# A change to a kernel

A Trainium2 kernel in raw Bass for eight cores. Each change is traced through the code before it is run; then its result is given, and at the end why.

## The inputs

From the reference program:

~~~python
D_MODEL = 1024
BATCH = 8
SEQ = 2048
DEPTH = 2
DEC_BATCH = 128
DEC_SEQ = 1
PAST_LEN = 16384
PAGE_SIZE = 128
N_EVEN = (DEPTH + 1) // 2
N_ODD = DEPTH // 2
D_POOL = D_MODEL // 2
POOL_WINDOWS = (2, 4, 8, 16)
N_POOL_GROUPS = len(POOL_WINDOWS)
POOL_GROUP = D_POOL // N_POOL_GROUPS
POOL_HIST = max(POOL_WINDOWS) - 1
D_CONV = D_MODEL // 2
CONV_WIDTH = 3
CONV_HIST = CONV_WIDTH - 1
D_IN_EVEN = D_POOL + 3 * D_CONV
D_MIX_EVEN = D_POOL + D_CONV
D_GATE = D_MODEL
CHUNK = 128
N_SG_HEADS = 8
SG_HEAD = D_GATE // N_SG_HEADS
D_FF = -(-8 * D_MODEL // (3 * 256)) * 256
EPS = 1e-6
kernel_name = "hybrid_pool_shortconv_chunkgmlp_decode_step"
def setup_inputs(seed: int = 0) -> dict:
    key = jax.random.key(seed)
    ks = jax.random.split(key, 24)
    nrm = lambda k, shape, s: jax.random.normal(k, shape, jnp.float32) * s
    return {
        "x_prompt": nrm(ks[0], (BATCH, SEQ, D_MODEL), 1.0),
        "x_sample": nrm(ks[1], (DEC_BATCH, DEC_SEQ, D_MODEL), 1.0),
        "state_pool": nrm(ks[2], (N_EVEN, DEC_BATCH, POOL_HIST, D_POOL), 1.0),
        "state_conv": nrm(ks[3], (N_EVEN, DEC_BATCH, CONV_HIST, D_CONV), 1.0),
        "norm_mix": 1.0 + nrm(ks[4], (DEPTH, D_MODEL), 0.05),
        "norm_ffn": 1.0 + nrm(ks[5], (DEPTH, D_MODEL), 0.05),
        "norm_final": 1.0 + nrm(ks[6], (D_MODEL,), 0.05),
        "w_in_even": nrm(ks[7], (N_EVEN, D_MODEL, D_IN_EVEN), D_MODEL ** -0.5),
        "w_pool": nrm(ks[8], (N_EVEN, N_POOL_GROUPS, POOL_GROUP, POOL_GROUP), POOL_GROUP ** -0.5),
        "pool_scale": 1.0 + nrm(ks[9], (N_EVEN, D_POOL), 0.1),
        "conv_w": nrm(ks[10], (N_EVEN, CONV_WIDTH, D_CONV), CONV_WIDTH ** -0.5),
        "w_out_even": nrm(ks[11], (N_EVEN, D_MIX_EVEN, D_MODEL), D_MIX_EVEN ** -0.5),
        "w_in_odd": nrm(ks[12], (N_ODD, D_MODEL, 2 * D_GATE), D_MODEL ** -0.5),
        "norm_sg": 1.0 + nrm(ks[13], (N_ODD, D_GATE), 0.05),
        "w_s": nrm(ks[14], (N_ODD, N_SG_HEADS, CHUNK, CHUNK), CHUNK ** -0.5),
        "b_s": 1.0 + nrm(ks[15], (N_ODD, N_SG_HEADS, CHUNK), 0.1),
        "w_out_odd": nrm(ks[16], (N_ODD, D_GATE, D_MODEL), D_GATE ** -0.5),
        "ffn_w_gate": nrm(ks[17], (DEPTH, D_MODEL, D_FF), D_MODEL ** -0.5),
        "ffn_w_up": nrm(ks[18], (DEPTH, D_MODEL, D_FF), D_MODEL ** -0.5),
        "ffn_w_down": nrm(ks[19], (DEPTH, D_FF, D_MODEL), D_FF ** -0.5),
    }
~~~

## The kernel

This version passes the check below. Parts that the changes do not touch are left out, as marked.

~~~python
import contextlib
import numpy as np
import concourse.bass as bass
import concourse.mybir as mybir
from concourse.bass_utils import run_bass_kernel_spmd
F32 = mybir.dt.float32
BF16 = mybir.dt.bfloat16
ALU = mybir.AluOpType
AF = mybir.ActivationFunctionType
AX = mybir.AxisListType
NCORES = 8
D = 1024
KC = 8
SEQ = 2048
NS = 16
T = SEQ + NS
DFF = 2816
NJ = DFF // 128
EPS = 1e-6
WINS = (2, 4, 8, 16)
W = 344
NT = 6
PL = W - NS
TU = ((0, 512), (512, 512), (1024, 512), (1536, 256), (1792, 272))
NB = 17
WSLOT = 4096
NWSLOT = 3
GROUPS = ((8, 8, 6), (6, 8, 8))
def prompt_width(n):
    return PL if n == NT - 1 else W
def ffn_groups(l):
    gs, j = [], 0
    for n in GROUPS[l]:
        gs.append(list(range(j, j + n)))
        j += n
    return gs
def dn_parts(chunks):
    half = (len(chunks) + 1) // 2
    return [chunks[:half], chunks[half:]]
# ... lines 40 to 47 left out
    def ffn(l):
        for g, chunks in enumerate(ffn_groups(l)):
            for jj in range(chunks[0] // 2, chunks[-1] // 2 + 1):
                plan.append((f"gu{l}_{jj}", 2 * KC * 256))
            for i, part in enumerate(dn_parts(chunks)):
                plan.append((f"dn{l}_{g}_{i}", len(part) * 1024))
# ... lines 54 to 67 left out
def _kmajor(w):
    C = w.shape[1]
    return w.reshape(KC, 128, C).transpose(1, 0, 2)
def pack_weights(inp):
    plan, offs, tot = weight_plan()
    out = np.empty((128, tot), np.float32)
    def put(name, arr):
        o, n = offs[name]
        a = np.ascontiguousarray(arr).reshape(128, -1)
        assert a.shape[1] == n, (name, a.shape, n)
        out[:, o:o + n] = a
# ... lines 79 to 89 left out
    for l in range(2):
        wg, wu, wd = inp["ffn_w_gate"][l], inp["ffn_w_up"][l], inp["ffn_w_down"][l]
        for jj in range(NJ // 2):
            g_ = _kmajor(wg[:, jj * 256:(jj + 1) * 256])
            u_ = _kmajor(wu[:, jj * 256:(jj + 1) * 256])
            put(f"gu{l}_{jj}", np.stack([g_, u_], axis=1))
        for g, chunks in enumerate(ffn_groups(l)):
            for i, part in enumerate(dn_parts(chunks)):
                r0, nch = part[0] * 128, len(part)
# ... lines 99 to 108 left out
VC_NMIX = 0
VC_NFFN = 16
VC_NFIN = 32
VC_PSCALE = 40
VC_CONVW = 44
NVEC = 56
def pack_vecs(inp):
    v = np.empty((128, NVEC), np.float32)
    def cols(a):
        return a.reshape(-1, 128).T
    v[:, VC_NMIX:VC_NMIX + 16] = cols(inp["norm_mix"].reshape(-1))
    v[:, VC_NFFN:VC_NFFN + 16] = cols(inp["norm_ffn"].reshape(-1))
    v[:, VC_NFIN:VC_NFIN + 8] = cols(inp["norm_final"])
    v[:, VC_PSCALE:VC_PSCALE + 4] = cols(inp["pool_scale"][0])
    v[:, VC_CONVW:VC_CONVW + 12] = cols(inp["conv_w"][0].reshape(-1))
    return v
class Mark:
    counted = False
    def __init__(self, sem):
        self.sem = sem
        self.value = {}
        self.n = 0
    def inc(self, *key):
        self.n += 1
        assert self.value.setdefault(key, self.n) == self.n, key
        return self.sem, 1
    def at(self, *key):
        return self.sem, self.value[key] if Mark.counted else 1
class Walk:
    def wait_ge(self, *a, **k):
        return self
    then_inc = matmul = activation = tensor_tensor = scalar_tensor_tensor = wait_ge
    tensor_scalar = tensor_reduce = tensor_copy = memset = affine_select = dma_start = wait_ge
def build_program():
    plan, offs, WTOT = weight_plan()
    nc = bass.Bass("TRN2", target_bir_lowering=False)
    def din(name, shape):
        return nc.dram_tensor(name, list(shape), F32, kind="ExternalInput").ap()
    def dout(name, shape):
        return nc.dram_tensor(name, list(shape), F32, kind="ExternalOutput").ap()
# ... lines 149 to 165 left out
    with contextlib.ExitStack() as st:
        def sb(name, n, dt, parts=128):
            return st.enter_context(nc.sbuf_tensor(name, [parts, n], dt))[:]
        def sem(name):
            return st.enter_context(nc.semaphore(name))
# ... lines 171 to 173 left out
        R1 = sb("R1", 8704, F32)
        ring = [sb(f"wring{i}", WSLOT, BF16) for i in range(NWSLOT)]
        Z = sb("Z", 3840, F32)
# ... lines 177 to 191 left out
        banks = [st.enter_context(nc.psum_tensor(f"bank{i}", [128, 512], F32))[:] for i in range(8)]
        epsc, nhalf = small[:, 33:34], small[:, 32:33]
        def xs(c, n):
            return x[:, (n * KC + c) * W:(n * KC + c + 1) * W]
        def hs(k, c0, w):
            return h[:, k * T + c0:k * T + c0 + w]
        def ms(s, c0, w):
            return mix[:, s * T + c0:s * T + c0 + w]
        def vec(i):
            return vecs[:, i:i + 1]
        P = [R1[:, g * (16 + T):(g + 1) * (16 + T)] for g in range(4)]
# ... lines 203 to 205 left out
        Zb = Z.bitcast(BF16)
# ... lines 207 to 217 left out
        sqtot = [Zb[:, 3440 + i * W:3440 + (i + 1) * W] for i in range(2)]
        gbuf = [Z[:, 2064 + i * 512:2064 + (i + 1) * 512] for i in range(2)]
        rsb = [Z[:, 3088 + i * W:3088 + (i + 1) * W] for i in range(2)]
        gv = mix[:, 1 * T:1 * T + 2048].bitcast(F32)
        vt2 = [mix[:, (2 + i) * T:(2 + i) * T + 2048].bitcast(F32) for i in range(2)]
        junk = mix[:, 0:1024]
        bsr = Z[:, 0:1024]
        vout = Z[0:16, 1024:2048]
        vN = R1.bitcast(BF16)
        SPECIAL = {"v_1": mix[:, 6 * T:6 * T + WSLOT], "u_0": mix[:, 4 * T:4 * T + WSLOT]}
# ... lines 228 to 231 left out
        load_of = {name: sum(slot_of[p] == slot_of[name] for p in ringed[:i + 1]) for i, name in enumerate(ringed)}
        def wt(name):
            if name in SPECIAL:
                return SPECIAL[name]
            return ring[slot_of[name]][:, 0:offs[name][1]]
        def landed(name):
            if name in SPECIAL:
                return s_own[name], 16
            return s_ring[slot_of[name]], 16 * load_of[name]
        s_x = [sem(f"x{n}_landed") for n in range(NT + 1)]
        s_in = {k: sem(f"{k}_landed") for k in ("vecs", "invc", "hp", "hc", "ws00", "wpool", "wsT", "gv", "bs")}
        s_store = {k: sem(f"{k}_stored") for k in ("ps", "pp", "conv", "v", "y")}
        mm = Mark(sem("product_done"))
        sqa, root, pcopy = Mark(sem("squares_by_act")), Mark(sem("root_made")), Mark(sem("p_copied"))
        conva, pooled, statea = Mark(sem("conv_by_act")), Mark(sem("pooled_scaled")), Mark(sem("states_by_act"))
        silu, gelv, gelu, pres = (Mark(sem("silu_done")), Mark(sem("v_by_act")), Mark(sem("u_gelu_done")),
                                  Mark(sem("last_x_times_gain")))
        sqv, scaled, convv, diff = (Mark(sem("squares_by_dve")), Mark(sem("h_scaled")), Mark(sem("conv_by_dve")),
                                    Mark(sem("pool_diff_done")))
        xacc, prod, vnorm, biased, gated, setv = (Mark(sem("x_added")), Mark(sem("gate_times_up")), Mark(sem("v_by_dve")),
                                                  Mark(sem("bias_added")), Mark(sem("gated")), Mark(sem("setup_by_dve")))
        sqp, psum, setp, vpow, fin = (Mark(sem("squares_by_pool")), Mark(sem("pool_sum_done")), Mark(sem("setup_by_pool")),
                                      Mark(sem("v_root_done")), Mark(sem("y_by_pool")))
        marks = (mm, sqa, root, pcopy, conva, pooled, statea, silu, gelv, gelu, pres, sqv, scaled, convv, diff,
                 xacc, prod, vnorm, biased, gated, setv, sqp, psum, setp, vpow, fin)
        FREED = {"p": (pcopy, "p"), "bx": (convv, "y"), "bc": (convv, "cc"), "bb": (convv, "bb"), "pm": (pooled, "pm"),
                 "n": (scaled, "n"), "x": (xacc, "x"), "g": (silu, "g"), "up": (prod, "up"), "v": (gelv, "v"),
                 "u": (gelu, "u"), "gm": (gated, "gm")}
        bank_of = {}
        turn = {"held": {}, "i": 0, "n": 0}
        def bank(*key):
            return banks[bank_of.get(key, 0)]
        UNITS = [(g, k) for k in range(NT) for g in (3, 2, 1, 0)]
# ... lines 265 to 277 left out
        def lag_units(it):
            return [it - 3] if it >= 3 else []
        def has_norm(stage):
            return stage in ("o0", "d0", "o1", "d1")
        def side_of(n):
            return () if n < 3 else (1, 4) if n < NT - 1 else (1, 4, 6)
        GCOL = {"s0": VC_NMIX, "o0": VC_NFFN, "d0": VC_NMIX + 8, "o1": VC_NFFN + 8}
        def tensor(E):
            turn["held"], turn["i"], turn["n"] = {}, 0, 0
            def open_bank(*key, nb=8, own=False):
                if own:
                    b = 6 + turn["n"] % 2
                    turn["n"] += 1
                else:
                    b = turn["i"] % nb
                    turn["i"] += 1
                old = turn["held"].get(b)
                if old:
                    by, what = FREED[old[0]]
                    E.wait_ge(*by.at(what, *old[1:]))
                turn["held"][b] = key
                bank_of[key] = b
                return banks[b]
            def chain(bk, w, pairs, *key):
                for i, (a, b) in enumerate(pairs):
                    ins = E.matmul(bk[:, 0:w], lhsT=a, rhs=b, start=(i == 0), stop=(i == len(pairs) - 1))
                ins.then_inc(*mm.inc(*key))
            def cols(Wt, c, stride, nk=KC):
                return [Wt[:, k * stride + c:k * stride + c + 128] for k in range(nk)]
            def ones_product(stage, n, own=True):
                bk = open_bank("n", stage, n, own=own)
                if stage == "s0":
                    E.wait_ge(*sqa.at(stage, n, 6))
                    E.wait_ge(*(sqv if n == 0 else sqp).at(stage, n, 7))
                    chain(bk, W, [(ones, s) for s in sq0], "n", stage, n)
                elif stage == "d1" and n == NT - 1:
                    E.wait_ge(*sqa.at(stage, n, 7))
                    E.wait_ge(*sqp.at(stage, n, 5))
                    i = (n * KC) % 6
                    chain(bk, W, [(ones, sqtot[n % 2]), (ones, sqone[(n * KC + 6) % 6]), (ones, sqone[(n * KC + 7) % 6])],
                          "n", stage, n)
                else:
                    E.wait_ge(*sqp.at(stage, n, 7))
                    chain(bk, W, [(ones, sqtot[n % 2])], "n", stage, n)
            def pool_product(un, nb=8):
                g, k = UNITS[un]
                bk = open_bank("pm", un, nb=nb)
                E.wait_ge(*diff.at(un))
                chain(bk, W, [(wpool[:, g * 128:(g + 1) * 128], ms(g, k * W, W))], "pm", un)
# ... lines 327 to 355 left out
            def out_proj(stage, prefix):
                left = [21, 22, 23] if stage == "o0" else []
                for n in range(NT):
                    for m in range(KC):
# ... lines 360 to 363 left out
                        if n == 0 and m % 4 == 0:
                            E.wait_ge(*landed(f"{prefix}_{m // 4}"))
                        if n == 0 and m == 0:
                            if stage == "o0":
                                E.wait_ge(*convv.at("bb", 3, NT - 1))
                                E.wait_ge(*pooled.at("pm", 20))
                            else:
                                E.wait_ge(*gated.at("gm", 7, 4))
                        if n == NT - 1 and m == 0 and stage == "o0":
                            E.wait_ge(*pooled.at("pm", 23))
                        chain(bk, W, [(l_, ms(k, n * W, W)) for k, l_ in enumerate(cols(Wt, (m % 4) * 128, 512))],
                              "x", stage, n, m)
                        if left:
                            pool_product(left.pop(0), nb=6)
            def ffn(l, before):
                late = 0
                for g, chunks in enumerate(ffn_groups(l)):
                    for jj in range(chunks[0] // 2, chunks[-1] // 2 + 1):
                        Wt = wt(f"gu{l}_{jj}")
                        for n in range(NT):
                            for ch in range(2):
                                for i, part in enumerate(("g", "up")):
                                    bk = open_bank(part, l, jj, n, ch, nb=6)
                                    if n == 0 and ch == 0 and i == 0:
                                        E.wait_ge(*landed(f"gu{l}_{jj}"))
                                    if g == 0 and jj == 0 and ch == 0 and i == 0:
                                        E.wait_ge(*scaled.at("n", before, n))
                                    chain(bk, W, [(Wt[:, i * 2048 + k * 256 + ch * 128:i * 2048 + k * 256 + ch * 128 + 128],
                                                   hs(k, n * W, W)) for k in range(KC)], part, l, jj, n, ch)
                                late += 1
                                if late == 3:
                                    ones_product(before, NT - 1)
                    tail = g == len(GROUPS[l]) - 1
                    stage = f"d{l}" if tail else f"d{l}_{g}"
                    parts = dn_parts(chunks)
                    for n in range(NT):
                        for m in range(KC):
                            if tail and n and m == (4 if l else 6):
                                ones_product(stage, n - 1)
                            bk = open_bank("x", stage, n, m, nb=6)
                            if n == 0 and m == 0:
                                E.wait_ge(*landed(f"dn{l}_{g}_0"))
                                E.wait_ge(*landed(f"dn{l}_{g}_1"))
                                E.wait_ge(*prod.at("up", l, chunks[-1] // 2, NT - 1, 1))
                            pairs = []
                            for i, part in enumerate(parts):
                                Wt = wt(f"dn{l}_{g}_{i}")
                                for o, c in enumerate(part):
                                    pairs.append((Wt[:, o * 1024 + m * 128:o * 1024 + (m + 1) * 128],
                                                  ms(c - chunks[0], n * W, W)))
                            chain(bk, W, pairs, "x", stage, n, m)
            out_proj("o0", "out0")
            ffn(0, "o0")
            for i in range(NB):
                nt = 128 if i < 16 else NS
                for hf in range(2):
                    bk = open_bank("v", i, hf, nb=6)
                    if i == 0:
                        E.wait_ge(*landed(f"v_{hf}"))
                    if i == 1 and hf == 0:
                        ones_product("d0", NT - 1)
# ... lines 425 to 457 left out
        def scalar(E):
            def squares0(n):
                if n >= 1:
                    E.wait_ge(*mm.at("n", "s0", n - 1))
                E.wait_ge(s_x[n], 16)
                for c in (0, 1, 3, 4, 6):
                    if n == 0 and c == 4:
                        E.wait_ge(s_x[NT], 16)
                    E.activation(out=sq0[c], in_=xs(c, n), func=AF.Square).then_inc(*sqa.inc("s0", n, c))
            def make_root(stage, n, to=None):
                bk = bank("n", stage, n)[:, 0:W]
                E.wait_ge(*mm.at("n", stage, n))
                E.activation(out=bk, in_=bk, func=AF.Ln, bias=epsc).then_inc(*root.inc("ln", stage, n))
                E.wait_ge(*root.at("ln", stage, n))
                E.activation(out=bk if to is None else to, in_=bk, func=AF.Exp,
                             scale=-0.5).then_inc(*root.inc("n", stage, n))
            def pool_scale(un):
                g, k = UNITS[un]
                E.wait_ge(*mm.at("pm", un))
                E.activation(out=ms(g, k * W, W), in_=bank("pm", un)[:, 0:W], func=AF.Copy,
                             scale=vec(VC_PSCALE + g)).then_inc(*pooled.inc("pm", un))
            def square(stage, n, m):
                s = n * KC + m
                if s >= 6:
                    o = s - 6
                    on, om = o // KC, o % KC
                    if stage == "d1" and on == NT - 1 and om >= 6:
                        E.wait_ge(*mm.at("n", stage, on))
                    else:
                        E.wait_ge(*sqp.at(stage, on, om if om else 1))
                E.wait_ge(*xacc.at("x", stage, n, m))
                E.activation(out=sqone[s % 6], in_=xs(m, n), func=AF.Square).then_inc(*sqa.inc(stage, n, m))
# ... lines 490 to 493 left out
            for what, a, b in first_stage():
# ... lines 495 to 503 left out
                else:
# ... lines 505 to 534 left out
                    else:
# ... lines 536 to 541 left out
                        E.activation(out=hsg[:, :, 2:3],
                                     in_=cc[:, PL + 2:PL + 18].rearrange("p (s o) -> p s o", o=1),
                                     func=AF.Copy).then_inc(*conva.inc("hc", j, n))
                    for un in lag_units(it):
                        pool_scale(un)
                    it += 1
            def x_squares(stage, hold=6):
                left = [21, 22, 23] if stage == "o0" else []
                for n in range(NT):
                    for m in range(KC):
                        if n and m == hold:
                            make_root(stage, n - 1, rsb[(n - 1) % 2] if stage == "d1" and side_of(n - 1) else None)
                        square(stage, n, m)
                        if stage == "d1" and m in side_of(n):
                            E.wait_ge(*sqa.at(stage, n, m))
                            E.activation(out=xs(m, n), in_=xs(m, n), func=AF.Copy,
                                         scale=vec(VC_NFIN + m)).then_inc(*pres.inc(n, m))
                        if left:
                            pool_scale(left.pop(0))
            def ffn(l, before):
                late = i = 0
                for g, chunks in enumerate(ffn_groups(l)):
                    for jj in range(chunks[0] // 2, chunks[-1] // 2 + 1):
                        for n in range(NT):
                            for ch in range(2):
                                if i >= 2:
                                    E.wait_ge(*prod.at(l, i - 2))
                                E.wait_ge(*mm.at("g", l, jj, n, ch))
                                E.activation(out=gbuf[i % 2][:, 0:W], in_=bank("g", l, jj, n, ch)[:, 0:W],
                                             func=AF.Silu).then_inc(*silu.inc("g", l, jj, n, ch))
                                i += 1
                                late += 1
                                if late == 3:
                                    make_root(before, NT - 1)
                x_squares(f"d{l}", 4 if l else 6)
            x_squares("o0")
            ffn(0, "o0")
            for i in range(NB):
# ... lines 580 to 585 left out
                for hf in range(2):
                    E.wait_ge(*mm.at("v", i, hf))
                    E.activation(out=vt[:, hf * 512:(hf + 1) * 512], in_=bank("v", i, hf)[0:nt, :],
                                 func=AF.Gelu).then_inc(*gelv.inc("v", i, hf))
                E.wait_ge(*gelv.at("v", i, 1))
                if i:
                    E.wait_ge(*vnorm.at("ms", i - 1))
                E.activation(out=junk[0:nt], in_=vt, func=AF.Square,
                             accum_out=ssv[0:nt, i:i + 1]).then_inc(*gelv.inc("ss", i))
# ... lines 595 to 613 left out
        def vector(E):
            def scale(stage, n, c):
                if c == 0:
                    E.wait_ge(*root.at("n", stage, n))
                ins = E.scalar_tensor_tensor(out=hs(c, n * W, W), in0=xs(c, n), scalar=vec(GCOL[stage] + c),
                                             in1=bank("n", stage, n)[:, 0:W], op0=ALU.mult, op1=ALU.mult)
                ins.then_inc(*(scaled.inc("n", stage, n) if c == KC - 1 else scaled.inc(stage, n, c)))
            def finish(n, c):
                if c in side_of(n):
                    return
                if c == 0:
                    E.wait_ge(*root.at("n", "d1", n))
                r = rsb[n % 2] if side_of(n) else bank("n", "d1", n)[:, 0:W]
                E.scalar_tensor_tensor(out=xs(c, n), in0=xs(c, n), scalar=vec(VC_NFIN + c), in1=r, op0=ALU.mult,
                                       op1=ALU.mult).then_inc(*(scaled.inc("n", "d1", n) if c == KC - 1
                                                                else scaled.inc("y", n, c)))
            def pool_diff(un):
                g, k = UNITS[un]
                wdw, c0, pw = WINS[g], k * W, prompt_width(k)
                S = prb[un % 2]
# ... lines 634 to 703 left out
            def add_x(stage, n, m):
                E.wait_ge(*mm.at("x", stage, n, m))
                E.tensor_tensor(out=xs(m, n), in0=bank("x", stage, n, m)[:, 0:W], in1=xs(m, n),
                                op=ALU.add).then_inc(*xacc.inc("x", stage, n, m))
            def x_tiles(stage, hold=6):
                todo = []
                for n in range(NT):
                    for m in range(KC):
                        if n and m == hold:
                            todo += [(n - 1, c) for c in range(KC)]
                        add_x(stage, n, m)
                        if m != hold:
                            for (t, c) in todo[:2]:
                                finish(t, c) if stage == "d1" else scale(stage, t, c)
                            del todo[:2]
                return todo
            def ffn(l, before, todo):
                late = i = 0
                for g, chunks in enumerate(ffn_groups(l)):
                    for jj in range(chunks[0] // 2, chunks[-1] // 2 + 1):
                        for n in range(NT):
                            for ch in range(2):
                                E.wait_ge(*mm.at("up", l, jj, n, ch))
                                E.wait_ge(*silu.at("g", l, jj, n, ch))
                                E.tensor_tensor(out=ms(2 * jj + ch - chunks[0], n * W, W),
                                                in0=bank("up", l, jj, n, ch)[:, 0:W], in1=gbuf[i % 2][:, 0:W],
                                                op=ALU.mult).then_inc(*prod.inc("up", l, jj, n, ch))
                                prod.value[l, i] = prod.n
                                i += 1
                                late += 1
                                for t, c in todo[:3]:
                                    scale(before, t, c)
                                del todo[:3]
                                if late == 3:
                                    todo += [(NT - 1, c) for c in range(KC)]
                    tail = g == len(GROUPS[l]) - 1
                    if tail:
                        todo = x_tiles(f"d{l}", 4 if l else 6)
                    else:
                        for n in range(NT):
                            for m in range(KC):
                                add_x(f"d{l}_{g}", n, m)
                    if l == 0 and g == 0:
                        E.wait_ge(s_in["ws00"], 16)
                        E.wait_ge(*setp.at("ident"))
                        for hh in range(8):
                            E.tensor_scalar(out=diag[:, hh * 16:(hh + 1) * 16], in0=ident16, scalar1=ws00[:, hh:hh + 1],
                                            scalar2=None, op0=ALU.mult).then_inc(*setv.inc("diag" if hh == 7 else f"diag{hh}"))
                return todo
            todo = x_tiles("o0")
# ... lines 754 to 794 left out
            todo = x_tiles("o1")
# ... lines 796 to 798 left out
        def gpsimd(E):
            def load(name):
                o, n = offs[name]
                E.dma_start(out=wt(name), in_=d_w[:, o:o + n]).then_inc(landed(name)[0], 16)
# ... lines 803 to 863 left out
            def x_sums(stage):
                for n in range(NT):
                    last = 5 if stage == "d1" and n == NT - 1 else 7
                    acc = sqacc[n % 2]
                    for m in range(1, last + 1):
                        s = n * KC + m
                        E.wait_ge(*sqa.at(stage, n, m))
                        if m > 1:
                            E.wait_ge(*sqp.at(stage, n, m - 1))
                        E.tensor_tensor(out=sqtot[n % 2] if m == last else acc, in0=sqone[(s - 1) % 6] if m == 1 else acc,
                                        in1=sqone[s % 6], op=ALU.add).then_inc(*sqp.inc(stage, n, m))
            def y_sides(n):
                for c in side_of(n):
                    E.wait_ge(*root.at("n", "d1", n))
                    E.wait_ge(*pres.at(n, c))
                    E.tensor_tensor(out=xs(c, n), in0=xs(c, n), in1=rsb[n % 2], op=ALU.mult).then_inc(*fin.inc(n, c))
            ring_ahead = ringed.index("gu0_1")
            def ring_next(*after):
                if ring_at[0] < len(ringed):
                    E.wait_ge(*mm.at(*after))
                    load(ringed[ring_at[0]])
                    ring_at[0] += 1
            ring_at = [ring_ahead]
            def ffn(l):
                for g, chunks in enumerate(ffn_groups(l)):
                    for jj in range(chunks[0] // 2, chunks[-1] // 2 + 1):
                        ring_next("up", l, jj, NT - 1, 1)
                    tail = g == len(GROUPS[l]) - 1
                    stage = f"d{l}" if tail else f"d{l}_{g}"
                    if tail:
                        x_sums(stage) if l == 0 else last_sums()
                    for i in range(2):
                        ring_next("x", stage, NT - 1, 7)
                    if l == 0 and g == 0:
                        E.dma_start(out=wsT, in_=d_wsT).then_inc(s_in["wsT"], 16)
                        E.wait_ge(s_in["wsT"], 16)
                        E.affine_select(out=wsT.rearrange("p (h t) -> p h t", h=8),
                                        in_=wsT.rearrange("p (h t) -> p h t", h=8),
                                        pattern=[[0, 8], [1, 128]], compare_op=ALU.is_ge, fill=0.0, base=0,
                                        channel_multiplier=-1).then_inc(*setp.inc("wsT"))
                    if l == 0 and g == 1:
                        load("v_1")
# ... lines 906 to 977 left out
        Mark.counted = False
# ... lines 979 to 982 left out
        Mark.counted = True
# ... lines 984 to 990 left out
_NC_CACHE = {}
def _get_program():
    if "nc" not in _NC_CACHE:
        _NC_CACHE["nc"] = build_program()
    return _NC_CACHE["nc"]
def _feat_major(a):
    n = a.shape[0]
    return a.T.reshape(KC, 128, n).transpose(1, 0, 2)
def kernel(x_prompt, x_sample, state_pool, state_conv, norm_mix, norm_ffn, norm_final,
# ... lines 1000 to 1035 left out
    R = res.results
# ... lines 1037 to 1057 left out
~~~

## The check

Each version is built for the chip and then run in the instruction-level simulator with its race detector on. The run must end, and the outputs must be finite and agree with the reference within bounds. A version can fail by a data race, a semaphore race, a deadlock, NaN or inf, wrong values, a read of memory that it has not written, or a refusal by the build. The simulator fills memory that was never written with NaN and refuses most reads of bytes that still belong to an earlier tile.

## Change 1, to the kernel above

~~~diff
--- before.py
+++ after.py
@@ -90,9 +90,8 @@
     for l in range(2):
         wg, wu, wd = inp["ffn_w_gate"][l], inp["ffn_w_up"][l], inp["ffn_w_down"][l]
         for jj in range(NJ // 2):
-            g_ = _kmajor(wg[:, jj * 256:(jj + 1) * 256])
-            u_ = _kmajor(wu[:, jj * 256:(jj + 1) * 256])
-            put(f"gu{l}_{jj}", np.stack([g_, u_], axis=1))
+            both = np.stack([_kmajor(w_[:, jj * 256:(jj + 1) * 256]) for w_ in (wg, wu)], axis=1)
+            put(f"gu{l}_{jj}", both.reshape(128, 2, KC, 2, 128).transpose(0, 1, 3, 2, 4))
         for g, chunks in enumerate(ffn_groups(l)):
             for i, part in enumerate(dn_parts(chunks)):
                 r0, nch = part[0] * 128, len(part)
@@ -218,6 +217,9 @@
         sqtot = [Zb[:, 3440 + i * W:3440 + (i + 1) * W] for i in range(2)]
         gbuf = [Z[:, 2064 + i * 512:2064 + (i + 1) * 512] for i in range(2)]
         rsb = [Z[:, 3088 + i * W:3088 + (i + 1) * W] for i in range(2)]
+        hT = R1.bitcast(BF16)[:, 0:12 * 3 * W]
+        part = [R1[:, 6192 + i * W:6192 + (i + 1) * W] for i in range(7)]
+        sumA = [Zb[:, i * 3440:i * 3440 + 3072] for i in range(2)]
         gv = mix[:, 1 * T:1 * T + 2048].bitcast(F32)
         vt2 = [mix[:, (2 + i) * T:(2 + i) * T + 2048].bitcast(F32) for i in range(2)]
         junk = mix[:, 0:1024]
@@ -238,6 +240,24 @@
             if name in SPECIAL:
                 return s_own[name], 16
             return s_ring[slot_of[name]], 16 * load_of[name]
+        def block_a(l, jj, q, i, k):
+            if q in ("A11", "A12", "S1", "A22"):
+                o = i * 2048 + ("A11", "A12", "S1", "A22").index(q) * 512 + k * 128
+                return wt(f"gu{l}_{jj}")[:, o:o + 128]
+            o = (("S2", "S3", "S4").index(q) * 2 + i) * 512 + k * 128
+            return sumA[(jj + 1) % 2][:, o:o + 128]
+        def block_b(q, p, k):
+            if q in ("B11", "B21"):
+                return hs(k + 4 * (q == "B21"), 2 * p * W, W)
+            if q in ("T1", "B22"):
+                return hs(k + 4 * (q == "B22"), (2 * p + 1) * W, W)
+            o = (("T2", "T3", "T4").index(q) * 4 + k) * 3 * W + p * W
+            return hT[:, o:o + W]
+        SEVEN = {1: ("Y", "A11", "B11"), 2: ("X", "A12", "B21"), 6: ("Y", "S2", "T2"), 5: ("Z", "S1", "T1"),
+                 7: ("Y", "S3", "T3"), 4: ("Y", "A22", "T4"), 3: ("Z", "S4", "B22")}
+        def runs(l, g):
+            chunks = ffn_groups(l)[g]
+            return [(jj, p) for jj in range(max(chunks[0] // 2, 1), chunks[-1] // 2 + 1) for p in range(NT // 2)]
         s_x = [sem(f"x{n}_landed") for n in range(NT + 1)]
         s_in = {k: sem(f"{k}_landed") for k in ("vecs", "invc", "hp", "hc", "ws00", "wpool", "wsT", "gv", "bs")}
         s_store = {k: sem(f"{k}_stored") for k in ("ps", "pp", "conv", "v", "y")}
@@ -252,11 +272,15 @@
                                                   Mark(sem("bias_added")), Mark(sem("gated")), Mark(sem("setup_by_dve")))
         sqp, psum, setp, vpow, fin = (Mark(sem("squares_by_pool")), Mark(sem("pool_sum_done")), Mark(sem("setup_by_pool")),
                                       Mark(sem("v_root_done")), Mark(sem("y_by_pool")))
-        marks = (mm, sqa, root, pcopy, conva, pooled, statea, silu, gelv, gelu, pres, sqv, scaled, convv, diff,
+        snap, silus, asum, tsum, added, prodv, prodp = (
+            Mark(sem("partial_copied")), Mark(sem("silu_of_sum")), Mark(sem("weight_sums")), Mark(sem("h_sums")),
+            Mark(sem("partial_added")), Mark(sem("gate_times_up_by_dve")), Mark(sem("gate_times_up_by_pool")))
+        marks = (snap, silus, asum, tsum, added, prodv, prodp, mm, sqa, root, pcopy, conva, pooled, statea, silu, gelv, gelu, pres, sqv, scaled, convv, diff,
                  xacc, prod, vnorm, biased, gated, setv, sqp, psum, setp, vpow, fin)
         FREED = {"p": (pcopy, "p"), "bx": (convv, "y"), "bc": (convv, "cc"), "bb": (convv, "bb"), "pm": (pooled, "pm"),
                  "n": (scaled, "n"), "x": (xacc, "x"), "g": (silu, "g"), "up": (prod, "up"), "v": (gelv, "v"),
-                 "u": (gelu, "u"), "gm": (gated, "gm")}
+                 "u": (gelu, "u"), "gm": (gated, "gm"), "Yg": (silus, "21"), "Yu": (prodv, "21"),
+                 "Xg": (added, "11", 0), "Xu": (added, "11", 1), "Zg": (added, "12", 0), "Zu": (added, "12", 1)}
         bank_of = {}
         turn = {"held": {}, "i": 0, "n": 0}
         def bank(*key):
@@ -284,8 +308,10 @@
         GCOL = {"s0": VC_NMIX, "o0": VC_NFFN, "d0": VC_NMIX + 8, "o1": VC_NFFN + 8}
         def tensor(E):
             turn["held"], turn["i"], turn["n"] = {}, 0, 0
-            def open_bank(*key, nb=8, own=False):
-                if own:
+            def open_bank(*key, nb=8, own=False, at=None):
+                if at is not None:
+                    b = at
+                elif own:
                     b = 6 + turn["n"] % 2
                     turn["n"] += 1
                 else:
@@ -293,8 +319,8 @@
                     turn["i"] += 1
                 old = turn["held"].get(b)
                 if old:
-                    by, what = FREED[old[0]]
-                    E.wait_ge(*by.at(what, *old[1:]))
+                    by, *what = FREED[old[0]]
+                    E.wait_ge(*by.at(*what, *old[1:]))
                 turn["held"][b] = key
                 bank_of[key] = b
                 return banks[b]
@@ -375,24 +401,56 @@
                               "x", stage, n, m)
                         if left:
                             pool_product(left.pop(0), nb=6)
+            def seven(l, u, jj, p, which):
+                b, qa, qb = SEVEN[which]
+                for i, gu in enumerate("gu"):
+                    if which == 1:
+                        bk = open_bank("Y" + gu, l, jj, p, at=2 * (u % 2) + i)
+                    elif which == 2:
+                        bk = open_bank("X" + gu, l, jj, p, at=4 + i)
+                    elif which == 5:
+                        bk = open_bank("Z" + gu, l, jj, p, at=6 + i)
+                    else:
+                        bk = bank(b + gu, l, jj, p)
+                    if which in (6, 7, 4):
+                        E.wait_ge(*snap.at({6: "a", 7: "b", 4: "c"}[which], i, l, jj, p))
+                    if which == 3:
+                        E.wait_ge(*added.at("22", i, l, jj, p))
+                    if which == 1 and i == 0 and p == 0:
+                        E.wait_ge(*landed(f"gu{l}_{jj}"))
+                    if which == 6 and i == 0 and p == 0:
+                        E.wait_ge(*asum.at(l, jj, 4))
+                    if which == 6 and i == 0 and jj == 1:
+                        E.wait_ge(*tsum.at(l, p, 4))
+                    for k in range(4):
+                        ins = E.matmul(bk[:, 0:W], lhsT=block_a(l, jj, qa, i, k), rhs=block_b(qb, p, k),
+                                       start=(k == 0 and which in (1, 2, 5)), stop=(k == 3), skip_group_check=True)
+                    ins.then_inc(*mm.inc(which, i, l, jj, p))
             def ffn(l, before):
-                late = 0
                 for g, chunks in enumerate(ffn_groups(l)):
-                    for jj in range(chunks[0] // 2, chunks[-1] // 2 + 1):
-                        Wt = wt(f"gu{l}_{jj}")
+                    if g == 0:
+                        Wt = wt(f"gu{l}_0")
                         for n in range(NT):
                             for ch in range(2):
-                                for i, part in enumerate(("g", "up")):
-                                    bk = open_bank(part, l, jj, n, ch, nb=6)
+                                for i, gu in enumerate(("g", "up")):
+                                    bk = open_bank(gu, l, 0, n, ch, nb=6)
                                     if n == 0 and ch == 0 and i == 0:
-                                        E.wait_ge(*landed(f"gu{l}_{jj}"))
-                                    if g == 0 and jj == 0 and ch == 0 and i == 0:
+                                        E.wait_ge(*landed(f"gu{l}_0"))
+                                    if ch == 0 and i == 0:
                                         E.wait_ge(*scaled.at("n", before, n))
-                                    chain(bk, W, [(Wt[:, i * 2048 + k * 256 + ch * 128:i * 2048 + k * 256 + ch * 128 + 128],
-                                                   hs(k, n * W, W)) for k in range(KC)], part, l, jj, n, ch)
-                                late += 1
-                                if late == 3:
+                                    chain(bk, W, [(Wt[:, i * 2048 + ch * 1024 + k * 128:i * 2048 + ch * 1024 + k * 128 + 128],
+                                                   hs(k, n * W, W)) for k in range(KC)], gu, l, 0, n, ch)
+                                if (n, ch) == (1, 0):
                                     ones_product(before, NT - 1)
+                    units = runs(l, g)
+                    seven(l, 0, *units[0], 1)
+                    for u, (jj, p) in enumerate(units):
+                        for which in (2, 6, 5, 7):
+                            seven(l, u, jj, p, which)
+                        if u + 1 < len(units):
+                            seven(l, u + 1, *units[u + 1], 1)
+                        for which in (4, 3):
+                            seven(l, u, jj, p, which)
                     tail = g == len(GROUPS[l]) - 1
                     stage = f"d{l}" if tail else f"d{l}_{g}"
                     parts = dn_parts(chunks)
@@ -404,7 +462,8 @@
                             if n == 0 and m == 0:
                                 E.wait_ge(*landed(f"dn{l}_{g}_0"))
                                 E.wait_ge(*landed(f"dn{l}_{g}_1"))
-                                E.wait_ge(*prod.at("up", l, chunks[-1] // 2, NT - 1, 1))
+                                E.wait_ge(*prodv.at("12", l, *units[-1]))
+                                E.wait_ge(*prodp.at("22", l, *units[-1]))
                             pairs = []
                             for i, part in enumerate(parts):
                                 Wt = wt(f"dn{l}_{g}_{i}")
@@ -558,21 +617,50 @@
                                          scale=vec(VC_NFIN + m)).then_inc(*pres.inc(n, m))
                         if left:
                             pool_scale(left.pop(0))
+            def copy_part(name, i, l, u, units, which):
+                jj, p = units[u]
+                t = part["abc".index(name) * 2 + i]
+                if u:
+                    free = {"a": prodp.at("11", l, *units[u - 1]), "b": prodv.at("12", l, *units[u - 1]),
+                            "c": prodp.at("22", l, *units[u - 1])}[name]
+                    E.wait_ge(*free)
+                E.wait_ge(*mm.at(which, i, l, jj, p))
+                E.activation(out=t, in_=bank("Y" + "gu"[i], l, jj, p)[:, 0:W],
+                             func=AF.Copy).then_inc(*snap.inc(name, i, l, jj, p))
+            def silu_part(to, l, jj, p):
+                t = part[{"11": 0, "12": 2, "22": 4}[to]]
+                E.wait_ge(*added.at(to, 0, l, jj, p))
+                E.activation(out=t, in_=t, func=AF.Silu).then_inc(*silus.inc(to, l, jj, p))
             def ffn(l, before):
-                late = i = 0
                 for g, chunks in enumerate(ffn_groups(l)):
-                    for jj in range(chunks[0] // 2, chunks[-1] // 2 + 1):
-                        for n in range(NT):
-                            for ch in range(2):
-                                if i >= 2:
-                                    E.wait_ge(*prod.at(l, i - 2))
-                                E.wait_ge(*mm.at("g", l, jj, n, ch))
-                                E.activation(out=gbuf[i % 2][:, 0:W], in_=bank("g", l, jj, n, ch)[:, 0:W],
-                                             func=AF.Silu).then_inc(*silu.inc("g", l, jj, n, ch))
-                                i += 1
-                                late += 1
-                                if late == 3:
-                                    make_root(before, NT - 1)
+                    if g == 0:
+                        for i, (n, ch) in enumerate([(n, ch) for n in range(NT) for ch in range(2)]):
+                            if i >= 2:
+                                E.wait_ge(*prod.at("up", l, 0, *divmod(i - 2, 2)))
+                            E.wait_ge(*mm.at("g", l, 0, n, ch))
+                            E.activation(out=gbuf[i % 2][:, 0:W], in_=bank("g", l, 0, n, ch)[:, 0:W],
+                                         func=AF.Silu).then_inc(*silu.inc("g", l, 0, n, ch))
+                            if i == 2:
+                                make_root(before, NT - 1)
+                    units = runs(l, g)
+                    for i in range(2):
+                        copy_part("a", i, l, 0, units, 1)
+                    for u, (jj, p) in enumerate(units):
+                        for i in range(2):
+                            copy_part("b", i, l, u, units, 6)
+                        silu_part("11", l, jj, p)
+                        for i in range(2):
+                            copy_part("c", i, l, u, units, 7)
+                        if u + 1 < len(units):
+                            for i in range(2):
+                                copy_part("a", i, l, u + 1, units, 1)
+                        silu_part("22", l, jj, p)
+                        if u:
+                            E.wait_ge(*prodv.at("21", l, *units[u - 1]))
+                        E.wait_ge(*mm.at(4, 0, l, jj, p))
+                        E.activation(out=part[6], in_=bank("Yg", l, jj, p)[:, 0:W],
+                                     func=AF.Silu).then_inc(*silus.inc("21", l, jj, p))
+                        silu_part("12", l, jj, p)
                 x_squares(f"d{l}", 4 if l else 6)
             x_squares("o0")
             ffn(0, "o0")
@@ -717,25 +805,60 @@
                                 finish(t, c) if stage == "d1" else scale(stage, t, c)
                             del todo[:2]
                 return todo
+            def h_sums(l, p):
+                def four(k0, n):
+                    return h.rearrange("p (k t) -> p k t", k=KC)[:, k0:k0 + 4, n * W:(n + 1) * W]
+                def t_(i):
+                    return hT.rearrange("p (q k t) -> p q k t", q=3, k=4)[:, i, :, p * W:(p + 1) * W]
+                b11, b12, b21, b22 = four(0, 2 * p), four(0, 2 * p + 1), four(4, 2 * p), four(4, 2 * p + 1)
+                E.wait_ge(*scaled.at("n", "o0" if l == 0 else "o1", 2 * p + 1))
+                E.tensor_tensor(out=t_(1), in0=b22, in1=b12, op=ALU.subtract).then_inc(*tsum.inc(l, p, 3))
+                E.wait_ge(*mm.at("up", l, 0, 2 * p + 1, 1))
+                E.wait_ge(*tsum.at(l, p, 3))
+                E.tensor_tensor(out=b12, in0=b12, in1=b11, op=ALU.subtract).then_inc(*tsum.inc(l, p, 1))
+                E.wait_ge(*tsum.at(l, p, 1))
+                E.tensor_tensor(out=t_(0), in0=b22, in1=b12, op=ALU.subtract).then_inc(*tsum.inc(l, p, 2))
+                E.wait_ge(*tsum.at(l, p, 2))
+                E.tensor_tensor(out=t_(2), in0=b21, in1=t_(0), op=ALU.subtract).then_inc(*tsum.inc(l, p, 4))
+            def add_part(to, i, l, jj, p, which, copied):
+                t = part[{"11": 0, "12": 2, "22": 4}[to] + i]
+                E.wait_ge(*mm.at(which, i, l, jj, p))
+                E.wait_ge(*snap.at(copied, i, l, jj, p))
+                E.tensor_tensor(out=t, in0=bank(("X" if to == "11" else "Z") + "gu"[i], l, jj, p)[:, 0:W], in1=t,
+                                op=ALU.add).then_inc(*added.inc(to, i, l, jj, p))
             def ffn(l, before, todo):
-                late = i = 0
                 for g, chunks in enumerate(ffn_groups(l)):
-                    for jj in range(chunks[0] // 2, chunks[-1] // 2 + 1):
-                        for n in range(NT):
-                            for ch in range(2):
-                                E.wait_ge(*mm.at("up", l, jj, n, ch))
-                                E.wait_ge(*silu.at("g", l, jj, n, ch))
-                                E.tensor_tensor(out=ms(2 * jj + ch - chunks[0], n * W, W),
-                                                in0=bank("up", l, jj, n, ch)[:, 0:W], in1=gbuf[i % 2][:, 0:W],
-                                                op=ALU.mult).then_inc(*prod.inc("up", l, jj, n, ch))
-                                prod.value[l, i] = prod.n
-                                i += 1
-                                late += 1
-                                for t, c in todo[:3]:
-                                    scale(before, t, c)
-                                del todo[:3]
-                                if late == 3:
-                                    todo += [(NT - 1, c) for c in range(KC)]
+                    c0 = chunks[0]
+                    if g == 0:
+                        for i, (n, ch) in enumerate([(n, ch) for n in range(NT) for ch in range(2)]):
+                            E.wait_ge(*mm.at("up", l, 0, n, ch))
+                            E.wait_ge(*silu.at("g", l, 0, n, ch))
+                            E.tensor_tensor(out=ms(ch, n * W, W), in0=bank("up", l, 0, n, ch)[:, 0:W],
+                                            in1=gbuf[i % 2][:, 0:W], op=ALU.mult).then_inc(*prod.inc("up", l, 0, n, ch))
+                            for t, c in todo[:3]:
+                                scale(before, t, c)
+                            del todo[:3]
+                            if i == 2:
+                                todo += [(NT - 1, c) for c in range(KC)]
+                            if (n, ch) in ((3, 0), (4, 1)):
+                                h_sums(l, n // 2 - 1)
+                        h_sums(l, 2)
+                    units = runs(l, g)
+                    for u, (jj, p) in enumerate(units):
+                        for i in range(2):
+                            add_part("11", i, l, jj, p, 2, "a")
+                        for i in range(2):
+                            add_part("22", i, l, jj, p, 5, "c")
+                        E.wait_ge(*mm.at(4, 1, l, jj, p))
+                        E.wait_ge(*silus.at("21", l, jj, p))
+                        E.tensor_tensor(out=ms(2 * jj + 1 - c0, 2 * p * W, W), in0=bank("Yu", l, jj, p)[:, 0:W], in1=part[6],
+                                        op=ALU.mult).then_inc(*prodv.inc("21", l, jj, p))
+                        for i in range(2):
+                            add_part("12", i, l, jj, p, 3, "b")
+                        E.wait_ge(*silus.at("12", l, jj, p))
+                        E.wait_ge(*added.at("12", 1, l, jj, p))
+                        E.tensor_tensor(out=ms(2 * jj - c0, (2 * p + 1) * W, W), in0=part[2], in1=part[3],
+                                        op=ALU.mult).then_inc(*prodv.inc("12", l, jj, p))
                     tail = g == len(GROUPS[l]) - 1
                     if tail:
                         todo = x_tiles(f"d{l}", 4 if l else 6)
@@ -884,10 +1007,49 @@
                     load(ringed[ring_at[0]])
                     ring_at[0] += 1
             ring_at = [ring_ahead]
+            def weight_sums(l, jj, steps):
+                slot = wt(f"gu{l}_{jj}").rearrange("p (i q c) -> p i q c", i=2, q=4)
+                to = sumA[(jj + 1) % 2].rearrange("p (q i c) -> p q i c", q=3, i=2)
+                a11, a12, a21, a22 = (slot[:, :, q, :] for q in range(4))
+                for step in steps:
+                    if step == 3:
+                        E.wait_ge(*landed(f"gu{l}_{jj}"))
+                        if jj >= 3:
+                            E.wait_ge(*mm.at(3, 1, l, jj - 2, NT // 2 - 1))
+                        E.tensor_tensor(out=to[:, 1], in0=a11, in1=a21, op=ALU.subtract).then_inc(*asum.inc(l, jj, 3))
+                    elif step == 1:
+                        E.wait_ge(*asum.at(l, jj, 3))
+                        E.tensor_tensor(out=a21, in0=a21, in1=a22, op=ALU.add).then_inc(*asum.inc(l, jj, 1))
+                    elif step == 2:
+                        E.wait_ge(*asum.at(l, jj, 1))
+                        E.tensor_tensor(out=to[:, 0], in0=a21, in1=a11, op=ALU.subtract).then_inc(*asum.inc(l, jj, 2))
+                    else:
+                        E.wait_ge(*asum.at(l, jj, 2))
+                        E.tensor_tensor(out=to[:, 2], in0=a12, in1=to[:, 0],
+                                        op=ALU.subtract).then_inc(*asum.inc(l, jj, 4))
+            def times(to, l, jj, p, c0):
+                i, s, n = {"11": (0, 2 * jj, 2 * p), "22": (4, 2 * jj + 1, 2 * p + 1)}[to]
+                E.wait_ge(*silus.at(to, l, jj, p))
+                E.wait_ge(*added.at(to, 1, l, jj, p))
+                E.tensor_tensor(out=ms(s - c0, n * W, W), in0=part[i], in1=part[i + 1],
+                                op=ALU.mult).then_inc(*prodp.inc(to, l, jj, p))
             def ffn(l):
                 for g, chunks in enumerate(ffn_groups(l)):
-                    for jj in range(chunks[0] // 2, chunks[-1] // 2 + 1):
-                        ring_next("up", l, jj, NT - 1, 1)
+                    c0, last = chunks[0], chunks[-1] // 2
+                    if g == 0:
+                        E.wait_ge(*sqp.at(("o0", "o1")[l], NT - 1, 7))
+                        weight_sums(l, 1, (3, 1, 2, 4))
+                        ring_next("up", l, 0, NT - 1, 1)
+                    for jj, p in runs(l, g):
+                        times("11", l, jj, p, c0)
+                        if p == 0 and jj > max(c0 // 2, 1):
+                            ring_next(3, 1, l, jj - 1, NT // 2 - 1)
+                        if jj < last:
+                            weight_sums(l, jj + 1, ((3, 1), (2,), (4,))[p])
+                        times("22", l, jj, p, c0)
+                    ring_next(3, 1, l, last, NT // 2 - 1)
+                    if g + 1 < len(GROUPS[l]):
+                        weight_sums(l, last + 1, (3, 1, 2, 4))
                     tail = g == len(GROUPS[l]) - 1
                     stage = f"d{l}" if tail else f"d{l}_{g}"
                     if tail:
~~~

### Trace

1. Hunks in order.
 - pack_weights: "gu" blocks become [gate/up][ch][k][128], 4096 wide.
 - Buffers: `hT` and `part` in R1, `sumA` in Z.
 - Helpers: `block_a`, `block_b`, `SEVEN`, `runs`.
 - Marks: seven new semaphores; FREED gains Y, X and Z keys.
 - open_bank: `at=` and starred `what`.
 - tensor ffn: jj=0 plain, then `seven`; the `dn` waits change.
 - scalar ffn: copies and silus.
 - vector ffn: `h_sums`, `add_part`, products.
 - gpsimd ffn: `weight_sums`, `times`, moved `ring_next`.

2. Packing. `both` is (128,2,8,256), then (128,2,8,2,128), transposed to (128,i,ch,k,128). The plain jj=0 path reads `i*2048 + ch*1024 + k*128`, which is the same order. Quarters of 512 are ch0/k0-3 (A11), ch0/k4-7 (A12), ch1/k0-3 (A21) and ch1/k4-7 (A22). `block_a` agrees, with S1 in quarter 2.

3. Algebra. Pool makes S3=A11-A21, S1=A21+A22, S2=S1-A11, S4=A12-S2. DVE makes T3=B22-B12, T1=B12-B11, T2=B22-T1 and T4=B21-T2. The last is the negative of the usual one, so C21 = P1+P6+P7+P4 needs no subtraction, and Y sums exactly that. Copies: a=P1, b=P1+P6, c=b+P7. C11=X+a=P1+P2. C22=Z+c with Z=P5. C12=Z+b with Z=P5+P3, giving P1+P6+P5+P3. All four are right. Destinations: 11→(2jj,2p), 22→(2jj+1,2p+1), 21→(2jj+1,2p), 12→(2jj,2p+1). These match.

4. Extents. `hT` is 12*3*344=12384 bf16 = 6192 fp32. `part` ends at 6192+2408=8600, under 8704. `sumA[1]` is Zb 3440..6512, under 7680. Inside Z it covers `sqtot` (3440..4128), `gbuf` (4128..6176) and the start of `rsb[0]`.

5. Does `sumA[0]` meet live square buffers? Its first write waits `sqp.at(("o0","o1")[l], NT - 1, 7)`, the end of Pool's sums, and that in turn waited for ACT's squares. The layout of Zb 0..3440 is in left-out lines. The later ACT squares of the tail wait `xacc`, which needs PE products issued after every gate/up product. Order holds for what is shown.

6. Does `sumA[1]` (first used by jj=2) meet `gbuf` or `sqtot`? Pool runs `times("11", l, 1, 0)` first. It waits `added.at("11", 1, ...)`, which DVE increments after all twelve jj=0 products in its queue, the last readers of `gbuf`. The Trainium skill calls the VectorE queue strict FIFO and says an instruction's semaphore update fires on completion. PE's read of `sqtot` precedes the product that `added` needed. From jj=3 on, `mm.at(3, 1, l, jj - 2, 2)` guards the reuse.

7. In-place writes. `b12 = b12 - b11` destroys B12 in h. Its readers are PE at jj=0, covered by `mm.at("up", l, 0, 2 * p + 1, 1)`, and T3, covered by `tsum`. No later product uses B12. B11, B21 and B22 stay. Pool's write of S1 over A21 waits `asum` 3, after the S3 read. PE first reads S1 in product 5, behind `asum ... 4` at product 6. `tsum` is awaited at jj=1 for each p, before T2, T1, T3, T4 and after only B11 and B21 were read.

8. PSUM. `start` is set only at k=0 of products 1, 2 and 5, each the first in its bank. Products 6, 7 and 4 add to Y after `snap` a, b, c of the same i; product 3 adds to Z after `added` 22. Each mid-group read is thus ordered, which the skill's PSUM page permits. Bank reuse: u=0 takes Y in 0,1, X in 4,5, Z in 6,7; u=1 takes Y in 2,3; u=2 returns to 0,1 behind `silus` "21" and `prodv` "21". Z waits `added` "12". FREED keys expand to `added.at("12", i, l, jj, p)`, matching its `inc`.

9. Is the removed `prod` wait before `dn` missed? The last six jj=0 holders sit in banks 0..5. Units 0 and 1 reopen all six behind `silu` or `prod`, so the last product is covered. `prodv` "12" and `prodp` "22" of the last unit cover the rest.

10. Scratch reuse. Copy a, b and c of unit u wait `prodp` 11, `prodv` 12 and `prodp` 22 of u-1. At u=0 of a new group there is no wait, but `mm.at(1, ...)` comes after the `dn` products, for which PE waited on `prodv` 12 and `prodp` 22. `part[6]` waits `prodv` 21 of u-1. Closed.

11. Is there a cycle? PE order is 2,6,5,7, next 1, then 4,3. ACT is b, silu 11, c, next a, silu 22, silu 21, silu 12. DVE is 11, 22, product 21, 12, product 12. Product 7 needs copy b (needs product 6); product 4 needs copy c (needs 7, and silu 11 ahead of it needs only products 1 and 2); next 1 needs u-1's Y readers; next copy a needs `times` 11 of u, which Pool reaches without later work; product 3 needs add 22, which needs 5 and copy c. Each edge points backwards.

12. Ring counts. Group of 8 starting at jj=0: one call after "up", two for jj=2 and 3, one at `last`, total 4 as before. Group 4..6: two plus one, 3. Layer 1's first group of 6: one plus one plus one, 3. At a group end, `weight_sums(last + 1)` follows the `ring_next` that can load it. `weight_sums(l, 1, ...)` needs gu_1 loaded before the "up" call. In layer 0, `ring_ahead` starts at gu0_1 and the calls after the out products are left out (gpsimd), so this is not settled by the printed lines.

13. R1 in layer 0. P lived there; its compute readers finish through `diff` and `pooled` before the last out products. Whether the "pp" or "ps" store reads P directly is in left-out lines (sync). `h_sums` carries no wait on `s_store`, so that access is the least protected, though `statea` suggests the states may be staged by ACT.

14. Operands. Every DVE add has one PSUM input; Pool touches SBUF only; all start at partition 0. Views are [128,4,344] and [128,2,512], shapes equal on both sides. Each new mark belongs to one engine.

15. Precision. S and T are rounded to bf16, and the C12 sum has four terms, so noise grows by a small factor over plain bf16 products. The bounds are not shown.

16. No printed line yields a fault. The riskiest new access is Pool's write of `sumA[1]` over `gbuf`, closed by `E.wait_ge(*added.at(to, 1, l, jj, p))` in `times`. Remaining doubt lies in the unseen store of P, the unseen gu0_1 load and the bf16 sums. The forecast is a pass.

Verdict before the run: it passes the check (chance of passing: 71 in 100).

### Result

The version passed the check. It also gave the right result on a Trainium2 chip.

## Why change 1 passed

A near version failed with a data race:

~~~text
RaceCondition: Single-core race (core 0)
WRITE(Z) without proper synchronization with prior op READ(Z) which is DVE instruction #290, but this WRITE is only synchronized with DVE instructions through #279.
Prior Instruction I-13463 : DVE TensorTensor out=[dt.bfloat16@mix_set+344:[[16512, 128], [1, 344]]] in=[dt.float32@bank5_set:[[512, 128], [1, 344]], dt.float32@Z_set+2064:[[3840, 128], [1, 344]]] op=AluOpType.mult  update:S[gate_times_up]++1
[cut]
~~~

From that version to this one:

~~~diff
--- before.py
+++ after.py
@@ -246,5 +246,5 @@
                 return wt(f"gu{l}_{jj}")[:, o:o + 128]
             o = (("S2", "S3", "S4").index(q) * 2 + i) * 512 + k * 128
-            return sumA[jj % 2][:, o:o + 128]
+            return sumA[(jj + 1) % 2][:, o:o + 128]
         def block_b(q, p, k):
             if q in ("B11", "B21"):
@@ -1010,5 +1010,5 @@
             def weight_sums(l, jj, steps):
                 slot = wt(f"gu{l}_{jj}").rearrange("p (i q c) -> p i q c", i=2, q=4)
-                to = sumA[jj % 2].rearrange("p (q i c) -> p q i c", q=3, i=2)
+                to = sumA[(jj + 1) % 2].rearrange("p (q i c) -> p q i c", q=3, i=2)
                 a11, a12, a21, a22 = (slot[:, :, q, :] for q in range(4))
                 for step in steps:
@@ -1038,4 +1038,5 @@
                     c0, last = chunks[0], chunks[-1] // 2
                     if g == 0:
+                        E.wait_ge(*sqp.at(("o0", "o1")[l], NT - 1, 7))
                         weight_sums(l, 1, (3, 1, 2, 4))
                         ring_next("up", l, 0, NT - 1, 1)
~~~

The place most likely to break is Z. `sumA[1]` is Zb 3440 to 6512, which is fp32 columns 1720 to 3256 of Z. It covers both `gbuf` buffers, which `gbuf[i % 2][:, 0:W]` still uses during all twelve jj=0 products. Pool makes the jj=1 sums while those products run.

The near version used `sumA[jj % 2]`, so jj=1 wrote `sumA[1]`. The message's prior read is a DVE product reading Z at 2064, which is `gbuf[0]`, with output at mix column 344. That is n=1, ch=0, i=2. The write is not named; likely it is the jj=1 `to[:, 1]` subtraction, whose ordering against DVE reached only #279, before #290.

With `sumA[(jj + 1) % 2]`, jj=1 writes `sumA[0]`, columns 0 to 1536, clear of `gbuf`. The added `E.wait_ge(*sqp.at(("o0", "o1")[l], NT - 1, 7))` places that write after the last square sum; the layout there is left out, and dropping this wait alone was not run. `sumA[1]` is first written for jj=2, after `times("11", l, 1, 0)` has waited `added`. DVE increments that after the twelve products, and the skill's VectorE queue is strict FIFO. The deciding rule, that a reused buffer's readers must be ordered first, comes from the message and the code.

The trace in hindsight. The forecast was right. Step 6 decided it: `sumA[1]` is first used by jj=2, and `added` orders Pool behind the twelve jj=0 products. The near run's race is on that same `gbuf` overlap.

Step 12 is false in "Group 4..6: two plus one, 3": no group spans jj 4 to 6. Layer 0's second group is jj 4 to 7, with three calls inside `runs` plus one at `last`, 4 in all; layer 0's group with 3 is jj 8 to 10.

Steps 5, 12 and 13 leaned on left-out lines: the layout of Zb 0 to 3440, the gu0_1 load and the stores of P. The passing run settles the doubts over the load, the stores and the bf16 bounds for these inputs.

To carry over. When a change lays alternating scratch over older buffers, compute which half the first iteration writes and find the wait that puts that write after the last reader of the bytes underneath.
